# Two-layer gated linear-attention trunk with feed-forward and eight-expert mixture

A Trainium2 kernel in Tile, and a series of changes to it. Each change is traced through the code, then its result is given.

The kernel takes 256 tokens of width 1024, as two blocks of 128 partitions, through two mixer layers; a dense feed-forward net follows the first and a mixture of eight experts follows the second. `Stream` loads weights on the sync queue into slots of 8 KiB per partition and splits each unit into a high and a low part, and `mm3` forms each product on TensorE as three matmuls. Generators wrapped in `Task` are stepped between matmuls, so that normalisation, attention, routing and scatter work interleaves with the weight products. On-chip tiles share slots by tag: `s2` has ten slots of 2 KiB, and `psy` and `psw` have four PSUM slots each; once all slots of a tag are held, a later tile waits until an earlier one has had its last access. Experts gather their rows from the split tiles `x2` by one-hot matmuls, and a `tc.If` block serves experts that were given more than 128 tokens.

## The inputs

The reference program's inputs, by name, type and shape:

~~~text
x: float32 [1, 256, 1024]
w_in: float32 [2, 1024, 2576]
gm_ws: float32 [2, 4, 128, 128]
gm_bs: float32 [2, 4, 128]
gm_ln_g: float32 [2, 512]
gm_ln_b: float32 [2, 512]
gla_wa2: float32 [2, 16, 256]
gla_ba: float32 [2, 256]
gla_norm_g: float32 [2, 512]
w_out: float32 [2, 1024, 1024]
ln_mix_g: float32 [2, 1024]
ln_mix_b: float32 [2, 1024]
ffn_w_gate: float32 [1, 1024, 2816]
ffn_w_up: float32 [1, 1024, 2816]
ffn_w_down: float32 [1, 2816, 1024]
router_w: float32 [1, 1024, 8]
exp_w_gate: float32 [1, 8, 1024, 3584]
exp_w_up: float32 [1, 8, 1024, 3584]
exp_w_down: float32 [1, 8, 3584, 1024]
ln_ffn_g: float32 [2, 1024]
ln_ffn_b: float32 [2, 1024]
~~~

## The kernel

This version passes the check below. Parts that the changes do not touch are left out, as marked.

~~~python
from contextlib import ExitStack
import concourse.bass as bass
import concourse.tile as tile
from concourse import mybir
from concourse.masks import make_identity
from concourse._compat import with_exitstack
F32 = mybir.dt.float32
F32R = mybir.dt.float32r
I32 = mybir.dt.int32
AF = mybir.ActivationFunctionType
ALU = mybir.AluOpType
AX = mybir.AxisListType
P = 128
D = 1024
KT = D // P
DEPTH = 2
H = 4
FF = 2816
FE = 3584
NE = 8
ALPHA = float((2 * DEPTH) ** 0.25)
LN_EPS = 1e-5
RMS_EPS = 1e-6
TAU = 16.0
NS = 16
NX = 2
NR = 6
NC = 3
NQ = 5
NB2 = 10
NB1 = 7
NBT = 15
YH = 11
LEAD = 18
LEAD_E = 8
@with_exitstack
def trunk(ctx: ExitStack, tc: tile.TileContext, x, w_in, gm_ws, gm_bs, gm_ln_g, gm_ln_b, gla_wa2, gla_ba,
          gla_norm_g, w_out, ln_mix_g, ln_mix_b, ffn_g, ffn_u, ffn_d, router_w, exp_g, exp_u, exp_d,
          ln_ffn_g, ln_ffn_b, out):
    nc = tc.nc
    x = x[0]
    out = out[0]
    const = ctx.enter_context(tc.tile_pool(name="const", bufs=1))
    wt = ctx.enter_context(tc.tile_pool(name="wt", bufs=1))
    act = ctx.enter_context(tc.tile_pool(name="act", bufs=2))
    mix_only = ctx.enter_context(ExitStack())
    mix = mix_only.enter_context(tc.tile_pool(name="mix", bufs=1))
    ps_y = ctx.enter_context(tc.tile_pool(name="psy", bufs=4, space=bass.MemoryType.PSUM))
    ps_w = ctx.enter_context(tc.tile_pool(name="psw", bufs=4, space=bass.MemoryType.PSUM))
    def f4(name, dt=F32, shape=(P, D)):
        return act.tile(list(shape), dt, tag="f4", name=name, bufs=2)
    def s2(name, dt=F32, shape=(P, 512)):
        return act.tile(list(shape), dt, tag="s2", name=name, bufs=NB2)
    def s1(name, dt=F32, shape=(P, 256)):
        return mix.tile(list(shape), dt, tag="s1", name=name, bufs=NB1)
    def tiny(name, n, dt=F32):
        return act.tile([P, n], dt, tag="tiny", name=name, bufs=NBT, padded_shape=[P, 32])
    def psy(name, shape=(P, 512), dt=F32):
        return ps_y.tile(list(shape), dt, tag="y", name=name)
    def psw(name, shape=(P, 512), dt=F32):
        return ps_w.tile(list(shape), dt, tag="w", name=name)
    ctx.enter_context(tc.manual_schedule())
    xf = [f4(f"xin{tb}") for tb in range(2)]
    nc.sync.dma_start(xf[0], x[0:P, :])
    warm = const.tile([P, 1], F32, name="warm")
    nc.vector.memset(warm, 0.0)
    nc.scalar.activation(warm, warm, AF.Gelu)
    ident = const.tile([P, P], F32, name="ident")
    make_identity(nc, ident)
    tri = s2("tri")[:, 0:P]
    nc.gpsimd.memset(tri, 1.0 / TAU)
    nc.gpsimd.affine_select(tri, tri, pattern=[[1, P]], compare_op=ALU.is_ge, fill=0.0, base=0,
                            channel_multiplier=-1)
    nc.gpsimd.memset(tri[0:64, 64:128], 0.0)
    suf = s2("suf")[:, 0:P]
    nc.gpsimd.memset(suf, 1.0 / TAU)
    nc.gpsimd.affine_select(suf, suf, pattern=[[-1, P]], compare_op=ALU.is_ge, fill=0.0, base=-1,
                            channel_multiplier=1)
    nc.gpsimd.memset(suf[64:128, 0:64], 0.0)
    cmask = const.tile([P, 2], F32, name="cmask")
    nc.gpsimd.memset(cmask, 0.0)
    nc.gpsimd.memset(cmask[0:64, 0:1], 1.0)
    nc.gpsimd.memset(cmask[64:128, 1:2], 1.0)
    tri_r = mix.tile([P, P], F32R, name="tri_r")
    nc.vector.tensor_copy(tri_r, tri)
    suf_r = mix.tile([P, P], F32R, name="suf_r")
    nc.vector.tensor_copy(suf_r, suf)
    cind_r = const.tile([P, 2], F32R, name="cind_r")
    nc.vector.tensor_scalar(cind_r, cmask, 1.0 / TAU, None, op0=ALU.mult)
    mask_i = tri_r.bitcast(I32)
    mhalf = const.tile([P, 4], F32, name="mhalf")
    nc.gpsimd.memset(mhalf, -0.5)
    qbd = []
    scT = []
    for tb in range(2):
        t = mix.tile([P, 2, 2, P], F32, name=f"qbd{tb}")
        nc.gpsimd.memset(t, 0.0)
        qbd.append(t)
        t = mix.tile([P, H, P], F32, name=f"scT{tb}")
        nc.gpsimd.memset(t, 0.0)
        scT.append(t)
    idle = list(range(NS))
    room = [wt] * NS
    class Stream:
        def __init__(self):
            self.plan, self.index, self.parts, self.raw, self.held = [], {}, {}, {}, {}
            self.loaded = self.split = self.freed = 0
            self.hold = False
            self.now = self.at = 0
            self.lead, self.reserve = LEAD, NR
        def add(self, key, src, a, b, pieces=1, ticks=4):
            self.index[key] = len(self.plan)
            self.plan.append((src, a, b, pieces, self.at))
            self.at += ticks
        def cols(self, key, w, c0, n, pieces=(1, 1), ticks=None):
            v = w[:, c0:c0 + n].rearrange("(k p) n -> p k n", p=P)
            kk = 2048 // n
            for u in range(KT // kk):
                self.add((*key, u), v[:, u * kk:u * kk + kk, :], kk, n, pieces[u], ticks or kk)
        def rows(self, key, w, r0, ticks=4):
            self.add(key, w[r0:r0 + 256, :].rearrange("(k p) n -> p k n", p=P), 2, D, 1, ticks)
        def slot(self, name, dt, a, b):
            n = idle.pop(0)
            t = room[n].tile([P, 2048], dt, tag=f"w{n}", name=name)
            return t[:, 0:a * b].rearrange("p (a b) -> p a b", a=a), n
        def load(self):
            i = self.loaded
            src, a, b, pieces, _ = self.plan[i]
            self.raw[i] = r, _ = self.slot(f"r{i}", F32, a, b)
            n = a // pieces
            for q in range(0, a, n):
                nc.sync.dma_start(r[:, q:q + n, :], src[:, q:q + n, :])
            self.loaded += 1
        def convert(self):
            for _ in self.converting():
                pass
        def converting(self):
            i = self.split
            src, a, b, pieces, _ = self.plan[i]
            if i == self.loaded:
# ... lines 141 to 164 left out
        def get(self, key):
            i = self.index[key]
            while self.split <= i:
                self.convert()
            return self.parts[i]
        def free(self, key):
            assert self.index[key] == self.freed, (key, self.index[key], self.freed)
            self.parts.pop(self.freed)
            idle.extend(self.held.pop(self.freed))
            self.freed += 1
    W = Stream()
    class Task:
        def __init__(self, gen):
            self.gen, self.wait, self.over = gen, 0, False
            side.append(self)
            self.step()
        def step(self):
            try:
                self.wait = next(self.gen)
            except StopIteration:
                self.over = True
        def finish(self):
            while not self.over:
                self.step()
# ... lines 189 to 199 left out
    def mm3(ps, xh, xl, wh, wl, start, stop):
        nc.tensor.matmul(ps, xh, wh, start=start, stop=False)
        nc.tensor.matmul(ps, xh, wl, start=False, stop=False)
        nc.tensor.matmul(ps, xl, wh, start=False, stop=stop)
    def split(dst_h, dst_l, src):
        nc.scalar.activation(dst_h, src, AF.Copy)
        nc.vector.tensor_tensor(dst_l, src, dst_h.bitcast(F32), op=ALU.subtract)
    def bcast(v, n):
        return v.rearrange("(o n) -> o n", o=1).broadcast_to([P, n])
    def load_gb(g, b, nm):
        r = []
        for v, n in ((g, "g"), (b, "b")):
            r.append([])
            for hf in range(2):
                t = s2(f"{n}{nm}{hf}")
                nc.gpsimd.dma_start(t, bcast(v[hf * 512:hf * 512 + 512], 512))
                r[-1].append(t)
        return r
    def rsqrt(dst, src, eps, n):
        nc.vector.tensor_scalar(dst, src, eps, None, op0=ALU.add)
        nc.gpsimd.tensor_tensor(dst, dst, mhalf[:, 0:n], op=ALU.pow)
    def norm(y, st, gt, bt, nm):
        mv = tiny(f"mv{nm}", 2)
        nc.vector.bn_aggr(mv, st)
        rs = tiny(f"rs{nm}", 1)
        rsqrt(rs, mv[:, 1:2], LN_EPS, 1)
        for hf in range(2):
            s = slice(hf * 512, hf * 512 + 512)
            nc.vector.scalar_tensor_tensor(y[:, s], y[:, s], mv[:, 0:1], gt[hf], op0=ALU.subtract, op1=ALU.mult)
            nc.vector.scalar_tensor_tensor(y[:, s], y[:, s], rs, bt[hf], op0=ALU.mult, op1=ALU.add)
    def to_T(tb, nm, xT):
        xh = act.tile([P, KT, P], F32R, tag="xh", name=f"xh{nm}{tb}")
        xl = act.tile([P, KT, P], F32R, tag="xl", name=f"xl{nm}{tb}")
        xT[tb] = xh, xl
        for hf in range(2):
# ... lines 235 to 239 left out
            if hf == 0:
                yield 2
    def ln_T(py, tb, gb, nm, xT, lag, release):
        W.hold = True
        st = tiny(f"st{nm}{tb}", 12)
# ... lines 245 to 253 left out
        if release:
            W.hold = False
            W.pump()
    def boundary(mm, py, gb, nm, xT, release=True):
        W.lead = 100
        mm(0)
        W.lead = LEAD
        t0 = Task(ln_T(py, 0, gb, nm, xT, 8, False))
        mm(1)
        t0.finish()
        return Task(ln_T(py, 1, gb, nm, xT, 10, release))
    def products(keys, xT, n, nm, done, ready=None, paired=False):
        if paired:
            for i, key in enumerate(keys):
                ps = [psw(f"{nm}{i}{tb}") for tb in range(2)]
                for u in range(2):
                    wh, wl = W.get((*key, u))
                    for tb in range(2):
                        xh, xl = xT[tb]
                        for j in range(4):
                            k = 4 * u + j
                            mm3(ps[tb], xh[:, k, :], xl[:, k, :], wh[:, j, :], wl[:, j, :], k == 0, k == KT - 1)
                            tick()
                        if u == 1:
                            done(i, tb, ps[tb])
                    W.free((*key, u))
            return
        for tb in range(2):
            if tb == 1 and ready is not None:
                ready.finish()
            for i, key in enumerate(keys):
                p = psw(f"{nm}{i}{tb}")
                kk = 2048 // n
                for u in range(KT // kk):
                    wh, wl = W.get((*key, u))
                    xh, xl = xT[tb]
                    for j in range(kk):
                        k = u * kk + j
                        mm3(p[:, 0:n], xh[:, k, :], xl[:, k, :], wh[:, j, :], wl[:, j, :], k == 0, k == KT - 1)
                        tick()
                    if tb == 1:
                        W.free((*key, u))
                done(i, tb, p)
    def transposed_parts(sg, nm, kt):
        tp = psw(f"th{nm}", (P, 4, P))
        for j in range(kt):
            nc.tensor.transpose(tp[:, j, :], sg[:, j * P:(j + 1) * P], ident)
        ch = act.tile([P, 4, P], F32R, tag="ch", name=f"ch{nm}", bufs=4)
        cl = act.tile([P, 4, P], F32R, tag="cl", name=f"cl{nm}", bufs=4)
        split(ch[:, 0:kt, :], cl[:, 0:kt, :], tp[:, 0:kt, :])
        return ch, cl
    def row_mm(py, key, ck, cl, first, last):
        wh, wl = W.get(key)
        for j in range(2):
            for hf in range(2):
                s = slice(hf * 512, hf * 512 + 512)
                mm3(py[hf], ck[:, j, :], cl[:, j, :], wh[:, j, s], wl[:, j, s], first and j == 0, last and j == 1)
            tick(2)
    wa_h, wa_l, wa2 = [], [], []
    stage = const.tile([P, P], F32, name="stage")
    nc.gpsimd.memset(stage, 0.0)
    cols = const.tile([P, H * DEPTH], F32, name="cols")
    def column_vectors():
        stp = psy("stp", (P, P))
        nc.tensor.transpose(stp, stage, ident)
        nc.vector.tensor_copy(cols, stp[:, 0:H * DEPTH])
    def bs_col(l, h):
        return cols[:, H * l + h:H * l + h + 1]
    def small_weights(l, queue, lag):
        t = s2(f"wa{l}", F32, (P, KT, 16))
        queue.dma_start(t, w_in[l, :, 2560:2576].rearrange("(k p) n -> p k n", p=P))
        t2 = mix.tile([17, 256], F32, tag="wa2", name=f"wa2_{l}")
        queue.dma_start(t2[0:16, :], gla_wa2[l])
        queue.dma_start(t2[16:17, :], gla_ba[l:l + 1, :])
        th = mix.tile([P, KT, 16], F32R, tag="wah", name=f"wah{l}")
        tl = mix.tile([P, KT, 16], F32R, tag="wal", name=f"wal{l}")
        yield lag
        split(th, tl, t)
        wa_h.append(th)
        wa_l.append(tl)
        wa2.append(t2)
    rw_h = const.tile([P, KT, NE], F32R, name="rw_h")
    rw_l = const.tile([P, KT, NE], F32R, name="rw_l")
    def router_weights():
        t = s2("rw", F32, (P, KT, NE))
        nc.gpsimd.dma_start(t, router_w[0].rearrange("(k p) n -> p k n", p=P))
        yield 40
        split(rw_h, rw_l, t)
    def mixer_plan(l):
        if l == 0:
            W.cols(("qk", l), w_in[l], 1024, 512, (4, 2), 8)
            W.cols(("v", l), w_in[l], 1536, 512, ticks=8)
        else:
            W.cols(("qk", l), w_in[l], 1024, 512)
            W.cols(("v", l), w_in[l], 1536, 512)
            W.at += 16
        W.cols(("gv", l), w_in[l], 512, 512)
        W.cols(("gu", l), w_in[l], 0, 512)
        W.at += 16
        W.cols(("og", l), w_in[l], 2048, 512)
        W.at += 8
        W.rows(("wo", l, 0), w_out[l], 0, 8)
        for u in range(1, 4):
            W.rows(("wo", l, u), w_out[l], u * 256)
        W.at += 12
    def mixer_small(l, queue):
        gmg = s2(f"gmg{l}")
        gmb = s2(f"gmb{l}")
# ... lines 362 to 370 left out
    def mixer(l, xT, small, ready, nxT):
# ... lines 372 to 376 left out
        def gated(i, tb, p):
            if i == 0:
                tasks["gv", tb] = Task(gated_v(tb, p))
            else:
                tasks["gu", tb] = Task(gated_u(tb, p))
# ... lines 382 to 429 left out
        def attend(i, tb, p):
            if i == 0:
                pqk[tb] = p
            else:
                vs[tb] = s2(f"v{l}{tb}")
                nc.scalar.activation(vs[tb], p, AF.Copy)
        def attention():
            yield 5 if l else 14
            z = psy(f"z{l}", (P, 2, 256))
            for tb in range(2):
                if tb == 1:
                    yield 6
                    if ready is not None:
                        ready.finish()
                xh, xl = xT[tb]
                pa = psy(f"pa{l}{tb}", (16, P))
                for k in range(KT):
                    mm3(pa, wa_h[l][:, k, :], wa_l[l][:, k, :], xh[:, k, :], xl[:, k, :], k == 0, k == KT - 1)
                aT = s1(f"aT{l}{tb}", F32, (17, P))
                nc.gpsimd.memset(aT, 1.0)
                nc.vector.tensor_copy(aT[0:16, :], pa)
                yield 5
                nc.tensor.matmul(z[:, tb, :], aT, wa2[l], start=True, stop=True)
            e = s2(f"e{l}", F32, (P, 2, 256))
            lh = s2(f"lh{l}", F32R, (P, 2, 256))
            ll = s2(f"ll{l}", F32R, (P, 2, 256))
            nc.scalar.activation(e, z, AF.Abs)
            nc.scalar.activation(e, e, AF.Exp, scale=-1.0)
            nc.scalar.activation(e, e, AF.Ln, bias=1.0)
            nc.vector.scalar_tensor_tensor(e, z, 0.0, e, op0=ALU.min, op1=ALU.subtract)
            split(lh, ll, e)
            yield 12
            pd = psy(f"pd{l}", (P, 2, 4))
            ebss, einvs = [], []
            for tb in range(2):
                pb = psy(f"pb{l}{tb}")
                for i, m in enumerate((tri_r, suf_r)):
                    o = pb[:, i * 256:i * 256 + 256]
                    nc.tensor.matmul(o, m, lh[:, tb, :], start=True, stop=False)
                    nc.tensor.matmul(o, m, ll[:, tb, :], start=False, stop=True)
                for p in range(2):
                    o = pd[:, tb, p * 2:p * 2 + 2]
                    nc.tensor.matmul(o, lh[:, tb, p * P:p * P + P], cind_r, start=True, stop=False)
                    nc.tensor.matmul(o, ll[:, tb, p * P:p * P + P], cind_r, start=False, stop=True)
                ebs = s2(f"ebs{l}{tb}")
                nc.scalar.activation(ebs, pb, AF.Exp)
                einv = s1(f"einv{l}{tb}")
                nc.scalar.activation(einv, pb[:, 0:256], AF.Exp, scale=-1.0)
                ebss.append(ebs)
                einvs.append(einv)
            dec = tiny(f"dec{l}", 8)
            nc.scalar.activation(dec, pd.rearrange("p a b -> p (a b)"), AF.Exp)
            yield 3
            qks, kdms, kTs = [], [], []
            for tb in range(2):
                ebs = ebss[tb]
                nc.vector.scalar_tensor_tensor(ebs[:, 0:256], pqk[tb][:, 0:256], 0.125, ebs[:, 0:256],
                                               op0=ALU.mult, op1=ALU.mult)
                kdm = s2(f"kdm{l}{tb}", F32, (P, 2, 256))
                for c in range(2):
                    if tb == 1 and c == 1:
                        continue
                    nc.vector.scalar_tensor_tensor(kdm[:, c, :], pqk[tb][:, 256:512], cmask[:, c:c + 1],
                                                   ebs[:, 256:512], op0=ALU.mult, op1=ALU.mult)
                nc.vector.tensor_tensor(ebs[:, 256:512], pqk[tb][:, 256:512], einvs[tb], op=ALU.mult)
                qks.append(ebs)
                kdms.append(kdm)
            for tb in range(2):
                yield 4
                pt = psy(f"qkT{l}{tb}")
                for j in range(4):
                    nc.tensor.transpose(pt[:, j * P:(j + 1) * P], qks[tb][:, j * P:(j + 1) * P], ident)
                kT = s1(f"kT{l}{tb}", F32, (P, 2, P))
                nc.scalar.activation(kT.rearrange("p a b -> p (a b)"), pt[:, 256:512], AF.Copy)
                for hh in range(2):
                    r = slice(64 * hh, 64 * hh + 64)
                    nc.scalar.activation(qbd[tb][r, :, hh, :], pt[r, 0:256].rearrange("p (a b) -> p a b", a=2),
                                         AF.Copy)
                kTs.append(kT)
            S = [None] * 4
            for c in range(3):
# ... lines 511 to 533 left out
            for tb in range(2):
                yield 3
                po = psy(f"o{l}{tb}", (P, H, P))
                for h in range(H):
                    p, hh = divmod(h, 2)
                    for c in (2 * tb, 2 * tb + 1):
                        r = slice(64 * (c % 2), 64 * (c % 2) + 64)
                        nc.tensor.matmul(po[r, h, :], scT[tb][:, h, r], vs[tb][:, h * P:(h + 1) * P], start=True,
                                         stop=c == 0)
                        if c > 0:
                            nc.tensor.matmul(po[r, h, :], qbd[tb][:, p, hh, r], S[c][:, p, :], start=False, stop=True)
                sq = s2(f"sq{l}{tb}", F32, (P, H, P))
                nc.scalar.activation(sq, po, AF.Square)
                ms = tiny(f"ms{l}{tb}", 4)
                nc.vector.tensor_reduce(ms, sq, axis=AX.X, op=ALU.add)
                nc.vector.tensor_scalar(ms, ms, 1.0 / P, RMS_EPS, op0=ALU.mult, op1=ALU.add)
                nc.gpsimd.tensor_tensor(ms, ms, mhalf, op=ALU.pow)
                on = sq
                for h in range(H):
                    nc.vector.scalar_tensor_tensor(on[:, h, :], po[:, h, :], ms[:, h:h + 1],
                                                   ngb[:, h * P:(h + 1) * P], op0=ALU.mult, op1=ALU.mult)
                ons[tb] = on
        def out_gate(i, tb, p):
            tasks["og", tb] = Task(gate_o(tb, p))
        def gate_o(tb, p):
            sg = s2(f"sg{l}{tb}")
            nc.scalar.activation(sg, p, AF.Silu)
            tasks["att"].finish()
            nc.vector.tensor_tensor(sg, ons[tb].rearrange("p a b -> p (a b)"), sg, op=ALU.mult)
            yield 3
            cat[tb][1] = transposed_parts(sg, f"b{l}{tb}", 4)
        tasks["att"] = Task(attention())
        products([("qk", l), ("v", l)], xT, 512, f"qv{l}", attend, ready, l == 0)
        products([("gv", l), ("gu", l)], xT, 512, f"gm{l}", gated)
        products([("og", l)], xT, 512, f"og{l}", out_gate)
        if l == DEPTH - 1:
            mix_only.close()
            more = ctx.enter_context(tc.tile_pool(name="more", bufs=1))
            room.extend([more] * NX)
            idle.extend(range(NS, NS + NX))
        gb = load_gb(ln_mix_g[l], ln_mix_b[l], f"mix{l}")
        py = [[psy(f"wo{l}{tb}{hf}") for hf in range(2)] for tb in range(2)]
        def out_mm(u, tb):
            tasks["gu", tb].finish()
            if u >= 2:
                tasks["og", tb].finish()
            ch, cl = cat[tb][u // 2]
            s = slice(2 * (u % 2), 2 * (u % 2) + 2)
            row_mm(py[tb], ("wo", l, u), ch[:, s, :], cl[:, s, :], u == 0, u == 3)
            if tb == 1:
                W.free(("wo", l, u))
        out_mm(0, 0)
        out_mm(0, 1)
        return boundary(lambda tb: [out_mm(u, tb) for u in (1, 2, 3)], py, gb, f"m{l}", nxT,
                        l + 1 < DEPTH)
    def hidden(pg, pu, nm, n):
        sg = s2(f"sg{nm}")
        nc.scalar.activation(sg[:, 0:n], pg[:, 0:n], AF.Silu)
        nc.vector.tensor_tensor(sg[:, 0:n], pu[:, 0:n], sg[:, 0:n], op=ALU.mult)
        return sg
    GROUPS = [(c, min(512, FF - c)) for c in range(0, FF, 512)]
    def ffn_plan():
        for g, (c0, n) in enumerate(GROUPS):
            W.cols(("fg", g), ffn_g[0], c0, n)
            W.cols(("fu", g), ffn_u[0], c0, n)
            W.at += 16
            if 0 < g < len(GROUPS) - 1:
                for u in range(2):
                    W.rows(("fd", 2 * g - 2 + u), ffn_d[0], ((g - 1) * 2 + u) * 256, 8)
        for u in range(FF // 256 - 3, FF // 256):
            W.rows(("fd", u), ffn_d[0], u * 256)
        W.at += 12
    def ffn(xT, ready, nxT, between):
        nu = FF // 256
        py = [[psy(f"fy{tb}{hf}") for hf in range(2)] for tb in range(2)]
        hT = {}
        def down(u, tb):
            if (u // 2, tb, 0) in hT:
                hT[u // 2, tb, 0].finish()
            ch, cl = hT[u // 2, tb]
            s = slice(2 * (u % 2), 2 * (u % 2) + 2)
            row_mm(py[tb], ("fd", u), ch[:, s, :], cl[:, s, :], u == 0, u == nu - 1)
            if tb == 1:
                W.free(("fd", u))
        for g, (c0, n) in enumerate(GROUPS):
            pgs = {}
            def finish(tb, pu, g=g, n=n):
                sg = hidden(pgs[tb], pu, f"f{g}{tb}", n)
                yield 4
                hT[g, tb] = transposed_parts(sg, f"f{g}{tb}", n // P)
            def done(i, tb, p):
                if i == 0:
                    pgs[tb] = p
                else:
                    hT[g, tb, 0] = Task(finish(tb, p))
# ... lines 629 to 637 left out
    NG = FE // 512
# ... lines 639 to 651 left out
    def moe_constants():
        iota = const.tile([P, P], F32, name="iota")
        nc.gpsimd.iota(iota, pattern=[[1, P]], base=0, channel_multiplier=0, allow_small_or_imprecise_dtypes=True)
        pri = const.tile([P, NE], F32, name="pri")
        nc.gpsimd.iota(pri, pattern=[[-1, NE]], base=NE, channel_multiplier=0, allow_small_or_imprecise_dtypes=True)
        ut = const.tile([P, P], F32, name="ut")
        nc.gpsimd.memset(ut, 1.0)
        nc.gpsimd.affine_select(ut, ut, pattern=[[1, P]], compare_op=ALU.is_ge, fill=0.0, base=-1,
                                channel_multiplier=-1)
        ones = const.tile([P, P], F32, name="ones")
        nc.gpsimd.memset(ones, 1.0)
        ecst = const.tile([P, 2], F32, name="ecst")
        nc.gpsimd.memset(ecst, 2.718281828459045)
        return iota, pri, ut, ones, ecst
    def moe(xT, ready, consts):
        iota, pri, ut, ones, ecst = consts
        lg = const.tile([P, 2, NE], F32, name="lg")
        plt = psy("plt", (P, 2, NE))
        lTs = []
        def logits(tb):
            xh, xl = xT[tb]
            pl = psy(f"lg{tb}", (NE, P))
            for k in range(KT):
                mm3(pl, rw_h[:, k, :], rw_l[:, k, :], xh[:, k, :], xl[:, k, :], k == 0, k == KT - 1)
            lT = s2(f"lT{tb}", F32, (NE, P))
            nc.scalar.activation(lT, pl, AF.Copy)
            lTs.append(lT)
        def bc(t):
            return t.to_broadcast([P, 2, NE])
        pri_b = pri.unsqueeze(1).to_broadcast([P, 2, NE])
        def first_max(src, nm):
            m = const.tile([P, 2, 1], F32, name=f"m{nm}")
            nc.vector.tensor_reduce(m, src, axis=AX.X, op=ALU.max)
            q = const.tile([P, 2, NE], F32, name=f"q{nm}")
            nc.vector.tensor_tensor(q, src, bc(m), op=ALU.is_equal)
            nc.vector.tensor_tensor(q, q, pri_b, op=ALU.mult)
            r = const.tile([P, 2, 1], F32, name=f"r{nm}")
            nc.vector.tensor_reduce(r, q, axis=AX.X, op=ALU.max)
            nc.vector.tensor_tensor(q, q, bc(r), op=ALU.is_equal)
            return m, q
        sel = const.tile([P, 2, NE], F32, name="sel")
        rk = const.tile([P, 2, NE], F32, name="rk")
        gates = const.tile([P, 2, NE], F32, name="gates")
        cnt_i = const.tile([P, 1], I32, name="cnt_i")
        x2 = [[None, None], [None, None]]
        def parts_of_x(tb):
            for part in range(2):
                x2[tb][part] = [s2(f"x2{part}{tb}{hf}", F32R) for hf in range(2)]
            for hf in range(2):
                split(x2[tb][0][hf], x2[tb][1][hf], xf[tb][:, hf * 512:hf * 512 + 512])
        def routing():
            yield 2
            logits(0)
            yield 14
            ready.finish()
            parts_of_x(0)
            logits(1)
            parts_of_x(1)
            yield 2
            for tb in range(2):
                nc.tensor.transpose(plt[:, tb, :], lTs[tb], ident[0:NE, 0:NE])
            nc.vector.tensor_copy(lg, plt)
            m1, oh1 = first_max(lg, "1")
            lg2 = const.tile([P, 2, NE], F32, name="lg2")
            nc.vector.scalar_tensor_tensor(lg2, oh1, -3.0e38, lg, op0=ALU.mult, op1=ALU.add)
            m2, oh2 = first_max(lg2, "2")
            nc.vector.tensor_tensor(sel, oh1, oh2, op=ALU.add)
            W.pump(1, 100)
            yield 6
            pr = psy("pr", (P, 2, NE))
            nc.tensor.matmul(pr[:, 0, :], ut, sel[:, 0, :], start=True, stop=True)
            nc.tensor.matmul(pr[:, 1, :], ut, sel[:, 1, :], start=True, stop=False)
            nc.tensor.matmul(pr[:, 1, :], ones, sel[:, 0, :], start=False, stop=True)
            pc = psy("pc", (P, NE))
            for tb in range(2):
                nc.tensor.matmul(pc, ones, sel[:, tb, :], start=tb == 0, stop=tb == 1)
            nc.vector.scalar_tensor_tensor(rk, pr, 1.0, sel, op0=ALU.add, op1=ALU.mult)
            nc.vector.tensor_scalar(rk, rk, -1.0, None, op0=ALU.add)
            experts[0].one_hot()
            W.pump(1, 100)
            yield 3
            yield from experts[0].gather()
            W.hold = False
            yield 60
            cnt = const.tile([P, 1], F32, name="cnt")
            nc.vector.tensor_reduce(cnt, pc, axis=AX.X, op=ALU.max)
            nc.vector.tensor_copy(cnt_i, cnt)
            w12 = const.tile([P, 2, 2], F32, name="w12")
            dl = const.tile([P, 2], F32, name="dl")
            nc.vector.tensor_tensor(dl, m2[:, :, 0], m1[:, :, 0], op=ALU.subtract)
            nc.gpsimd.tensor_tensor(dl, ecst, dl, op=ALU.pow)
            nc.vector.tensor_scalar(w12[:, 0, :], dl, 1.0, None, op0=ALU.add)
            nc.vector.reciprocal(w12[:, 0, :], w12[:, 0, :])
            nc.vector.tensor_tensor(w12[:, 1, :], dl, w12[:, 0, :], op=ALU.mult)
            for tb in range(2):
                nc.vector.tensor_scalar(gates[:, tb, :], oh1[:, tb, :], w12[:, 0, tb:tb + 1], None, op0=ALU.mult)
                nc.vector.scalar_tensor_tensor(gates[:, tb, :], oh2[:, tb, :], w12[:, 1, tb:tb + 1], gates[:, tb, :],
                                               op0=ALU.mult, op1=ALU.add)
                nc.vector.tensor_scalar(xf[tb], xf[tb], ALPHA, None, op0=ALU.mult)
        class Expert:
            def __init__(self, nm, rank, gate):
                self.nm, self.rank, self.gate = nm, rank, gate
                self.hT = {}
            def one_hot(self):
                nm = self.nm
                self.oh = act.tile([P, 2, P], F32R, tag="oh", name=f"oh{nm}")
                for tb in range(2):
                    nc.vector.tensor_scalar(self.oh[:, tb, :], iota, self.rank(tb), None, op0=ALU.is_equal)
            def pick(self, p, src):
                for j in range(4):
                    n = 0
                    for tb in range(2):
                        for part in range(2):
                            nc.tensor.matmul(p[:, j, :], src(tb, part, j), self.oh[:, tb, :], start=n == 0,
                                             stop=n == 3)
                            n += 1
            def gather_from_scratch(self):
                self.one_hot()
                yield 4
                yield from self.gather()
            def gather(self):
# ... lines 773 to 776 left out
                self.pt = act.tile([P, 2, P], F32R, tag="pt", name=f"pt{nm}")
                nc.scalar.activation(self.pt, tp, AF.Copy)
                xh = act.tile([P, KT, P], F32R, tag="xh", name=f"exh{nm}")
                xl = act.tile([P, KT, P], F32R, tag="xl", name=f"exl{nm}")
                self.x = xh, xl
                for hf in range(2):
                    p = psw(f"gx{nm}{hf}", (P, 4, P))
                    self.pick(p, lambda tb, part, j: x2[tb][part][hf][:, j * P:(j + 1) * P])
                    split(xh[:, hf * 4:hf * 4 + 4, :], xl[:, hf * 4:hf * 4 + 4, :], p)
                    if hf == 0:
                        yield 2
            def product(self, units, nm):
                xh, xl = self.x
                p = psw(nm)
                for u, ((wh, wl), free) in enumerate(units):
                    for j in range(4):
                        k = 4 * u + j
                        mm3(p, xh[:, k, :], xl[:, k, :], wh[:, j, :], wl[:, j, :], k == 0, k == KT - 1)
                        tick()
                    free()
                return p
            def finish(self, g, pg, pu):
                sg = hidden(pg, pu, f"e{self.nm}{g}", 512)
                yield YH
                self.hT[g] = transposed_parts(sg, f"e{self.nm}{g}", 4)
            def down(self, g, units):
                if g == 0:
                    self.y = [psy(f"ey{self.nm}{hf}") for hf in range(2)]
                ch, cl = self.hT[g]
                for u, ((wh, wl), free) in enumerate(units):
                    for j in range(2):
                        k = 2 * u + j
                        for hf in range(2):
                            s = slice(hf * 512, hf * 512 + 512)
                            mm3(self.y[hf], ch[:, k, :], cl[:, k, :], wh[:, j, s], wl[:, j, s],
                                g == 0 and k == 0, g == NG - 1 and k == 3)
                        tick(2)
                    free()
            def scatter(self):
                yp = []
                for hf in range(2):
                    yh = act.tile([P, 512], F32R, tag="ch", name=f"yh{self.nm}{hf}", bufs=4)
                    yl = act.tile([P, 512], F32R, tag="cl", name=f"yl{self.nm}{hf}", bufs=4)
                    split(yh, yl, self.y[hf])
                    yp.append((yh, yl))
                yield 3
                for hf in range(2):
                    yh, yl = yp[hf]
                    s = slice(hf * 512, hf * 512 + 512)
                    for tb in range(2):
                        p = (psw, psy)[hf](f"sc{self.nm}{hf}{tb}")
                        nc.tensor.matmul(p, self.pt[:, tb, :], yh, start=True, stop=False)
                        nc.tensor.matmul(p, self.pt[:, tb, :], yl, start=False, stop=True)
                        nc.vector.scalar_tensor_tensor(xf[tb][:, s], p, self.gate(tb), xf[tb][:, s],
                                                       op0=ALU.mult, op1=ALU.add)
                    yield 2
        def stream(keys):
            for key in keys:
                yield W.get(key), lambda: W.free(key)
        experts = [Expert(str(e), lambda tb, e=e: rk[:, tb, e:e + 1], lambda tb, e=e: gates[:, tb, e:e + 1])
                   for e in range(NE)]
        pgs = {}
        first = [None, None]
        tasks = {}
        def first_done(i, tb, p):
            if i == 0:
                pgs[tb] = p
                return
            sg = hidden(pgs[tb], p, f"e0_{tb}", 512)
            first[tb] = [act.tile([P, 512], F32R, tag=t, name=f"{t}e{tb}", bufs=4) for t in ("ch", "cl")]
            split(*first[tb], sg)
        W.reserve = NQ
        tasks["route"] = Task(routing())
        products([("eg", 0, 0), ("eu", 0, 0)], xT, 512, "e0", first_done, ready)
        while W.hold:
            tasks["route"].step()
        W.lead, W.reserve = LEAD_E, NC
        def first_hidden():
            yield 4
            p = psw("gh", (P, 4, P))
            experts[0].pick(p, lambda tb, part, j: first[tb][part][:, j * P:(j + 1) * P])
            ch = act.tile([P, 4, P], F32R, tag="ch", name="che0f", bufs=4)
            cl = act.tile([P, 4, P], F32R, tag="cl", name="cle0f", bufs=4)
            split(ch, cl, p)
            experts[0].hT[0] = ch, cl
        prev = (experts[0], 0)
        hidden_tasks = {}
        for e, ex in enumerate(experts):
            for g in range(NG):
# ... lines 866 to 878 left out
                if pgr == NG - 1:
                    Task(px.scatter())
                prev = (ex, g)
                hidden_tasks[e, g] = task
                if g == NG - 3 and e + 1 < NE:
                    tasks["gather", e + 1] = Task(experts[e + 1].gather_from_scratch())
        gb, _ = W.slot("gb", F32, 2, D)
        for i, v in enumerate((ln_ffn_g[1], ln_ffn_b[1])):
            nc.sync.dma_start(gb[:, i, :], bcast(v, D))
        px, pgr = prev
        hidden_tasks[NE - 1, NG - 1].finish()
        px.down(pgr, stream([("ed", int(px.nm), pgr, u) for u in range(2)]))
        Task(px.scatter()).finish()
        most = nc.values_load(cnt_i[0:1, 0:1], min_val=0, max_val=2 * P)
        with tc.If(most > P):
            num = const.tile([P, 1], F32, name="num")
            nc.vector.memset(num, 0.0)
            eid = const.tile([P, NE], F32, name="eid")
            nc.vector.tensor_scalar(eid, pri, -1.0, float(NE), op0=ALU.mult, op1=ALU.add)
            with tc.For_i(0, NE) as ei:
                mine = tiny("mine", NE)
                nc.vector.tensor_scalar(mine, eid, num, None, op0=ALU.is_equal)
                rg = tiny("rg", 4)
                for i, t in enumerate((rk, gates)):
                    for tb in range(2):
# ... lines 904 to 908 left out
                def w(t):
                    return t[0, bass.ds(ei, 1)].rearrange("o a b -> (o a) b")
                def units(plan):
                    own = Stream()
                    plan(own)
                    for key in list(own.index):
                        yield own.get(key), lambda: own.free(key)
                def cols_of(t, g):
                    return units(lambda o: o.cols((), w(t), g * 512, 512))
                def rows_of(g):
                    return units(lambda o: [o.rows((u,), w(exp_d), (g * 2 + u) * 256) for u in range(2)])
                ex = Expert("z", lambda tb: rg[:, tb:tb + 1], lambda tb: rg[:, 2 + tb:3 + tb])
                Task(ex.gather_from_scratch()).finish()
                for g in range(NG):
                    pg = ex.product(cols_of(exp_g, g), f"egz{g}")
                    pu = ex.product(cols_of(exp_u, g), f"euz{g}")
                    Task(ex.finish(g, pg, pu)).finish()
                    ex.down(g, rows_of(g))
                Task(ex.scatter()).finish()
        return [[gb[:, i, hf * 512:hf * 512 + 512] for hf in range(2)] for i in range(2)]
    mixer_plan(0)
    ffn_plan()
    mixer_plan(1)
    moe_plan()
    W.load()
    nc.sync.dma_start(xf[1], x[P:2 * P, :])
    W.load()
    wa = small_weights(0, nc.sync, 0)
    next(wa)
    W.load()
    for l in range(DEPTH):
        nc.sync.dma_start(stage[H * l:H * l + H, :], gm_bs[l])
    small = mixer_small(0, nc.sync)
    pre = psy("pre", (P, P))
    for _ in range(14):
        nc.tensor.transpose(pre, ident, ident)
# ... lines 945 to 954 left out
    W.convert()
    for _ in wa:
        pass
    W.pump()
    nxT = [None, None]
    ready = mixer(0, xT, small, None, nxT)
    xT, nxT = nxT, [None, None]
    def small_of_1():
        small.append(mixer_small(1, nc.gpsimd))
    small = []
    ready = ffn(xT, ready, nxT, {0: lambda: Task(small_weights(1, nc.gpsimd, 40)), 1: lambda: Task(router_weights()),
                                 2: small_of_1})
    xT, nxT = nxT, [None, None]
    ready = mixer(1, xT, small[0], ready, nxT)
    consts = moe_constants()
    gb = moe(nxT, ready, consts)
    for tb in range(2):
        st = tiny(f"stz{tb}", 12)
        for hf in range(2):
            nc.vector.bn_stats(st[:, hf * 6:hf * 6 + 6], xf[tb][:, hf * 512:hf * 512 + 512])
        norm(xf[tb], st, *gb, f"z{tb}")
        for hf in range(2):
            s = slice(hf * 512, hf * 512 + 512)
            nc.sync.dma_start(out[tb * P:(tb + 1) * P, s], xf[tb][:, s])
_INS = ['x', 'w_in', 'gm_ws', 'gm_bs', 'gm_ln_g', 'gm_ln_b', 'gla_wa2', 'gla_ba', 'gla_norm_g', 'w_out',
        'ln_mix_g', 'ln_mix_b', 'ffn_w_gate', 'ffn_w_up', 'ffn_w_down', 'router_w', 'exp_w_gate', 'exp_w_up',
        'exp_w_down', 'ln_ffn_g', 'ln_ffn_b']
def kernel(**inputs):
    import numpy as np
# ... lines 984 to 987 left out
    for name in _INS:
        a = np.ascontiguousarray(inputs[name])
        arrays[f"in_{name}"] = a
        args.append(nc.dram_tensor(f"in_{name}", a.shape, mybir.dt.from_np(a.dtype), kind="ExternalInput").ap())
    args.append(nc.dram_tensor("out_0", (1, 256, D), F32, kind="ExternalOutput").ap())
# ... lines 993 to 997 left out
~~~

## The check

Each version is built for the chip and then run in the instruction-level simulator with its race detector on. The run must end, and the outputs must be finite and agree with the reference within bounds. A version can fail by a data race (a PSUM bank conflict among them), a semaphore race, a deadlock, NaN or inf, wrong values, a read of memory that it has not written, or a refusal by the build. The simulator fills memory that was never written with NaN and refuses most reads of bytes that still belong to an earlier tile. Tile gives a tile its slot at its first write; tiles of one tag take their slots in the order in which the code first writes them, while other ready work may be reordered; a deadlock over slots is found when the kernel is built.

## Change 1, to the kernel above

This one passes the check and is taken as given; a later change starts from it.

~~~diff
--- before.py
+++ after.py
@@ -22,15 +22,14 @@
 LN_EPS = 1e-5
 RMS_EPS = 1e-6
 TAU = 16.0
-NS = 16
+NS = 15
 NX = 2
 NR = 6
 NC = 3
 NQ = 5
-NB2 = 10
+NB2 = 13
 NB1 = 7
 NBT = 15
-YH = 11
 LEAD = 18
 LEAD_E = 8
 @with_exitstack
@@ -451,13 +450,14 @@
                 yield 5
                 nc.tensor.matmul(z[:, tb, :], aT, wa2[l], start=True, stop=True)
             e = s2(f"e{l}", F32, (P, 2, 256))
+            la = s2(f"la{l}", F32, (P, 2, 256))
             lh = s2(f"lh{l}", F32R, (P, 2, 256))
             ll = s2(f"ll{l}", F32R, (P, 2, 256))
             nc.scalar.activation(e, z, AF.Abs)
             nc.scalar.activation(e, e, AF.Exp, scale=-1.0)
             nc.scalar.activation(e, e, AF.Ln, bias=1.0)
-            nc.vector.scalar_tensor_tensor(e, z, 0.0, e, op0=ALU.min, op1=ALU.subtract)
-            split(lh, ll, e)
+            nc.vector.scalar_tensor_tensor(la, z, 0.0, e, op0=ALU.min, op1=ALU.subtract)
+            split(lh, ll, la)
             yield 12
             pd = psy(f"pd{l}", (P, 2, 4))
             ebss, einvs = [], []
@@ -483,16 +483,17 @@
             qks, kdms, kTs = [], [], []
             for tb in range(2):
                 ebs = ebss[tb]
-                nc.vector.scalar_tensor_tensor(ebs[:, 0:256], pqk[tb][:, 0:256], 0.125, ebs[:, 0:256],
+                qk = s2(f"qkd{l}{tb}")
+                nc.vector.scalar_tensor_tensor(qk[:, 0:256], pqk[tb][:, 0:256], 0.125, ebs[:, 0:256],
                                                op0=ALU.mult, op1=ALU.mult)
+                nc.vector.tensor_tensor(qk[:, 256:512], pqk[tb][:, 256:512], einvs[tb], op=ALU.mult)
                 kdm = s2(f"kdm{l}{tb}", F32, (P, 2, 256))
                 for c in range(2):
                     if tb == 1 and c == 1:
                         continue
                     nc.vector.scalar_tensor_tensor(kdm[:, c, :], pqk[tb][:, 256:512], cmask[:, c:c + 1],
                                                    ebs[:, 256:512], op0=ALU.mult, op1=ALU.mult)
-                nc.vector.tensor_tensor(ebs[:, 256:512], pqk[tb][:, 256:512], einvs[tb], op=ALU.mult)
-                qks.append(ebs)
+                qks.append(qk)
                 kdms.append(kdm)
             for tb in range(2):
                 yield 4
@@ -548,7 +549,7 @@
                 nc.vector.tensor_reduce(ms, sq, axis=AX.X, op=ALU.add)
                 nc.vector.tensor_scalar(ms, ms, 1.0 / P, RMS_EPS, op0=ALU.mult, op1=ALU.add)
                 nc.gpsimd.tensor_tensor(ms, ms, mhalf, op=ALU.pow)
-                on = sq
+                on = s2(f"on{l}{tb}", F32, (P, H, P))
                 for h in range(H):
                     nc.vector.scalar_tensor_tensor(on[:, h, :], po[:, h, :], ms[:, h:h + 1],
                                                    ngb[:, h * P:(h + 1) * P], op0=ALU.mult, op1=ALU.mult)
@@ -566,11 +567,6 @@
         products([("qk", l), ("v", l)], xT, 512, f"qv{l}", attend, ready, l == 0)
         products([("gv", l), ("gu", l)], xT, 512, f"gm{l}", gated)
         products([("og", l)], xT, 512, f"og{l}", out_gate)
-        if l == DEPTH - 1:
-            mix_only.close()
-            more = ctx.enter_context(tc.tile_pool(name="more", bufs=1))
-            room.extend([more] * NX)
-            idle.extend(range(NS, NS + NX))
         gb = load_gb(ln_mix_g[l], ln_mix_b[l], f"mix{l}")
         py = [[psy(f"wo{l}{tb}{hf}") for hf in range(2)] for tb in range(2)]
         def out_mm(u, tb):
@@ -673,7 +669,7 @@
             pl = psy(f"lg{tb}", (NE, P))
             for k in range(KT):
                 mm3(pl, rw_h[:, k, :], rw_l[:, k, :], xh[:, k, :], xl[:, k, :], k == 0, k == KT - 1)
-            lT = s2(f"lT{tb}", F32, (NE, P))
+            lT = s1(f"lT{tb}", F32, (NE, P))
             nc.scalar.activation(lT, pl, AF.Copy)
             lTs.append(lT)
         def bc(t):
@@ -797,7 +793,7 @@
                 return p
             def finish(self, g, pg, pu):
                 sg = hidden(pg, pu, f"e{self.nm}{g}", 512)
-                yield YH
+                yield 13
                 self.hT[g] = transposed_parts(sg, f"e{self.nm}{g}", 4)
             def down(self, g, units):
                 if g == 0:
@@ -824,7 +820,7 @@
                     yh, yl = yp[hf]
                     s = slice(hf * 512, hf * 512 + 512)
                     for tb in range(2):
-                        p = (psw, psy)[hf](f"sc{self.nm}{hf}{tb}")
+                        p = psw(f"sc{self.nm}{hf}{tb}")
                         nc.tensor.matmul(p, self.pt[:, tb, :], yh, start=True, stop=False)
                         nc.tensor.matmul(p, self.pt[:, tb, :], yl, start=False, stop=True)
                         nc.vector.scalar_tensor_tensor(xf[tb][:, s], p, self.gate(tb), xf[tb][:, s],
@@ -843,7 +839,7 @@
                 pgs[tb] = p
                 return
             sg = hidden(pgs[tb], p, f"e0_{tb}", 512)
-            first[tb] = [act.tile([P, 512], F32R, tag=t, name=f"{t}e{tb}", bufs=4) for t in ("ch", "cl")]
+            first[tb] = s2(f"sh{tb}", F32R), s2(f"sl{tb}", F32R)
             split(*first[tb], sg)
         W.reserve = NQ
         tasks["route"] = Task(routing())
@@ -882,9 +878,6 @@
                 hidden_tasks[e, g] = task
                 if g == NG - 3 and e + 1 < NE:
                     tasks["gather", e + 1] = Task(experts[e + 1].gather_from_scratch())
-        gb, _ = W.slot("gb", F32, 2, D)
-        for i, v in enumerate((ln_ffn_g[1], ln_ffn_b[1])):
-            nc.sync.dma_start(gb[:, i, :], bcast(v, D))
         px, pgr = prev
         hidden_tasks[NE - 1, NG - 1].finish()
         px.down(pgr, stream([("ed", int(px.nm), pgr, u) for u in range(2)]))
@@ -925,7 +918,6 @@
                     Task(ex.finish(g, pg, pu)).finish()
                     ex.down(g, rows_of(g))
                 Task(ex.scatter()).finish()
-        return [[gb[:, i, hf * 512:hf * 512 + 512] for hf in range(2)] for i in range(2)]
     mixer_plan(0)
     ffn_plan()
     mixer_plan(1)
@@ -967,7 +959,8 @@
     xT, nxT = nxT, [None, None]
     ready = mixer(1, xT, small[0], ready, nxT)
     consts = moe_constants()
-    gb = moe(nxT, ready, consts)
+    moe(nxT, ready, consts)
+    gb = load_gb(ln_ffn_g[1], ln_ffn_b[1], "ffn1")
     for tb in range(2):
         st = tiny(f"stz{tb}", 12)
         for hf in range(2):
~~~

## Change 2, to the kernel above

~~~diff
--- before.py
+++ after.py
@@ -30,7 +30,7 @@
 NB2 = 10
 NB1 = 7
 NBT = 15
-YH = 11
+YH = 13
 LEAD = 18
 LEAD_E = 8
 @with_exitstack
@@ -797,7 +797,7 @@
                 return p
             def finish(self, g, pg, pu):
                 sg = hidden(pg, pu, f"e{self.nm}{g}", 512)
-                yield YH
+                yield 13
                 self.hT[g] = transposed_parts(sg, f"e{self.nm}{g}", 4)
             def down(self, g, units):
                 if g == 0:
@@ -824,7 +824,7 @@
                     yh, yl = yp[hf]
                     s = slice(hf * 512, hf * 512 + 512)
                     for tb in range(2):
-                        p = (psw, psy)[hf](f"sc{self.nm}{hf}{tb}")
+                        p = psw(f"sc{self.nm}{hf}{tb}")
                         nc.tensor.matmul(p, self.pt[:, tb, :], yh, start=True, stop=False)
                         nc.tensor.matmul(p, self.pt[:, tb, :], yl, start=False, stop=True)
                         nc.vector.scalar_tensor_tensor(xf[tb][:, s], p, self.gate(tb), xf[tb][:, s],
@@ -843,7 +843,7 @@
                 pgs[tb] = p
                 return
             sg = hidden(pgs[tb], p, f"e0_{tb}", 512)
-            first[tb] = [act.tile([P, 512], F32R, tag=t, name=f"{t}e{tb}", bufs=4) for t in ("ch", "cl")]
+            first[tb] = s2(f"sh{tb}", F32R), s2(f"sl{tb}", F32R)
             split(*first[tb], sg)
         W.reserve = NQ
         tasks["route"] = Task(routing())
~~~

The change takes the `first` parts of expert 0 from `s2` instead of the `ch` and `cl` tags, sends every scatter product through `psw`, and lengthens the wait in `finish` to 13. Two things are to be checked: whether ten `s2` slots hold `x2`, `sg` and the `first` tiles live together, and whether the four `psw` slots come free in first-write order when `scatter` interleaves with the products.

`parts_of_x` writes eight `s2` tiles, four per `tb`. `routing` reaches both calls after `yield 2` and `yield 14`, and the `tb` 0 pass of `products` makes 2 x 8 ticks before `first_done` forms `sg`. The other two slots hold `lT0` and `lT1` until the transposes into `plt` read them; then `sg` and `sh0` take those. In `split`, `nc.vector.tensor_tensor(dst_l, src, dst_h.bitcast(F32), op=ALU.subtract)` makes the first write of `sl0`, an eleventh tile for ten slots.

That instruction itself reads `sg` and `sh0`, so neither leaves before it runs. The `x2` tiles are read by the `gather` of every expert. The `xh` tag has two slots, so expert 2's `xh` waits for an earlier expert's products, and these leave `psw` only through `hidden`, whose `sg` is an `s2` tile written after `sl0`. The circle is closed.

The `psw` place holds: the running product `pg`, the tile of `transposed_parts` and a step's two scatter tiles are four, and each scatter tile is read by the next vector line. The slots of `s2` deadlock.

Verdict: it deadlocks.

Result: the version deadlocked.

~~~text
DeadlockException: Deadlock detected!
Tile r73_3382 (needed by I-3383, InstDMACopy from kernel.py::132) is waiting for a slot of tag 'w15' of pool 'wt' (bufs=1); all of that tag's slots are held by r65_3005.
Tile sl0_3337 (needed by I-3339, InstTensorTensor from kernel.py::206) is waiting for a slot of tag 's2' of pool 'act' (bufs=10); all of that tag's slots are held by sge0_0_3333, sh0_3336, x2000_3290, x2001_3291, x2010_3325, x2011_3326, x2100_3292, x2101_3293, x2110_3327, x2111_3328.
If the tiles on a line above must be live at the same time, raise bufs= for their tag or give some of them another tag.
  line 993, in kernel: with tile.TileContext(nc) as tc:
~~~

## Change 3, to the kernel above

~~~diff
--- before.py
+++ after.py
@@ -30,7 +30,7 @@
 NB2 = 10
 NB1 = 7
 NBT = 15
-YH = 11
+YH = 13
 LEAD = 18
 LEAD_E = 8
 @with_exitstack
@@ -206,13 +206,13 @@
         nc.vector.tensor_tensor(dst_l, src, dst_h.bitcast(F32), op=ALU.subtract)
     def bcast(v, n):
         return v.rearrange("(o n) -> o n", o=1).broadcast_to([P, n])
-    def load_gb(g, b, nm):
+    def load_gb(g, b, nm, queue=nc.gpsimd):
         r = []
         for v, n in ((g, "g"), (b, "b")):
             r.append([])
             for hf in range(2):
                 t = s2(f"{n}{nm}{hf}")
-                nc.gpsimd.dma_start(t, bcast(v[hf * 512:hf * 512 + 512], 512))
+                queue.dma_start(t, bcast(v[hf * 512:hf * 512 + 512], 512))
                 r[-1].append(t)
         return r
     def rsqrt(dst, src, eps, n):
@@ -882,9 +882,7 @@
                 hidden_tasks[e, g] = task
                 if g == NG - 3 and e + 1 < NE:
                     tasks["gather", e + 1] = Task(experts[e + 1].gather_from_scratch())
-        gb, _ = W.slot("gb", F32, 2, D)
-        for i, v in enumerate((ln_ffn_g[1], ln_ffn_b[1])):
-            nc.sync.dma_start(gb[:, i, :], bcast(v, D))
+        gb = load_gb(ln_ffn_g[1], ln_ffn_b[1], "ffn1", nc.sync)
         px, pgr = prev
         hidden_tasks[NE - 1, NG - 1].finish()
         px.down(pgr, stream([("ed", int(px.nm), pgr, u) for u in range(2)]))
@@ -925,7 +923,7 @@
                     Task(ex.finish(g, pg, pu)).finish()
                     ex.down(g, rows_of(g))
                 Task(ex.scatter()).finish()
-        return [[gb[:, i, hf * 512:hf * 512 + 512] for hf in range(2)] for i in range(2)]
+        return gb
     mixer_plan(0)
     ffn_plan()
     mixer_plan(1)
~~~

The change loads the final gains and biases into four `s2` tiles through `load_gb` on the sync queue, at the point where `W.slot` supplied `gb`, and raises `YH` to 13. Two things are to be checked: whether `s2` has slots for these tiles beside `x2` and `sg` through the `tc.If` block, and whether the longer wait leaves each `hT` entry ready before `down` reads it.

`load_gb` makes four `s2` tiles, in the order `gffn10`, `gffn11`, `bffn10`, `bffn11`. At that line the eight `x2` tiles are still live, because `Task(ex.gather_from_scratch()).finish()` inside `tc.If` reads them through `pick`. The last expert's `sg` holds a ninth slot until its transposes are done. Once they are, the two gain tiles hold the two slots that remain, and `bffn10` is an eleventh live tile for ten slots.

The gain tiles are read only by `norm`, after `moe` returns. The `x2` tiles wait for the `tc.If` block, which is scheduled as one unit and contains `ex.finish`. There `hidden` writes an `sg`, an `s2` tile whose first write comes after those of `bffn10` and `bffn11`. So `bffn10` waits for the block, and the block waits for `bffn10`.

The longer wait does no harm at the last group: `Task.finish` steps while `not self.over`, whatever `self.wait` is, and `hidden_tasks[NE - 1, NG - 1].finish()` stands before `px.down`. The build stops on the `s2` slots.

Verdict: it deadlocks.

Result: the version deadlocked.

~~~text
DeadlockException: Deadlock detected!
Tile bffn10_10734 (needed by I-10735, InstDMACopy from kernel.py::215) is waiting for a slot of tag 's2' of pool 'act' (bufs=10); all of that tag's slots are held by gffn10_10730, gffn11_10732, x2000_3290, x2001_3291, x2010_3325, x2011_3326, x2100_3292, x2101_3293, x2110_3327, x2111_3328.
If the tiles on a line above must be live at the same time, raise bufs= for their tag or give some of them another tag.
  line 991, in kernel: with tile.TileContext(nc) as tc:
~~~

## Change 4, on top of change 1

~~~diff
--- before.py
+++ after.py
@@ -27,7 +27,7 @@
 NR = 6
 NC = 3
 NQ = 5
-NB2 = 13
+NB2 = 12
 NB1 = 7
 NBT = 15
 LEAD = 18
@@ -567,6 +567,11 @@
         products([("qk", l), ("v", l)], xT, 512, f"qv{l}", attend, ready, l == 0)
         products([("gv", l), ("gu", l)], xT, 512, f"gm{l}", gated)
         products([("og", l)], xT, 512, f"og{l}", out_gate)
+        if l == DEPTH - 1:
+            mix_only.close()
+            more = ctx.enter_context(tc.tile_pool(name="more", bufs=1))
+            room.extend([more] * NX)
+            idle.extend(range(NS, NS + NX))
         gb = load_gb(ln_mix_g[l], ln_mix_b[l], f"mix{l}")
         py = [[psy(f"wo{l}{tb}{hf}") for hf in range(2)] for tb in range(2)]
         def out_mm(u, tb):
@@ -669,7 +674,7 @@
             pl = psy(f"lg{tb}", (NE, P))
             for k in range(KT):
                 mm3(pl, rw_h[:, k, :], rw_l[:, k, :], xh[:, k, :], xl[:, k, :], k == 0, k == KT - 1)
-            lT = s1(f"lT{tb}", F32, (NE, P))
+            lT = s2(f"lT{tb}", F32, (NE, P))
             nc.scalar.activation(lT, pl, AF.Copy)
             lTs.append(lT)
         def bc(t):
~~~

The change lowers `s2` to twelve slots, again closes `mix` in the last mixer and opens `more` for `NX` extra weight slots, and returns `lT` to `s2`. Two things are to be checked: whether no access to a `mix` tile remains pending when `more` reuses its bytes, and whether twelve `s2` slots hold `x2`, `sg` and both pairs of `first` tiles at their peak.

`Task.__init__` calls `self.step()`, and the first step of `gate_o` runs `tasks["att"].finish()` before its `yield 3`. So when `products([("og", l)], ...)` returns, `attention` has issued all its accesses to `qbd`, `scT`, `kT` and `tri_r`. `lT` no longer comes from `s1`, so no later line writes a `mix` tile. `more` can take those bytes.

`parts_of_x` fills eight `s2` slots that every expert's `gather` reads. `first_done` for `tb` 0 leaves `sh0` and `sl0`, ten in all; its `sg` goes, and so do both `lT` after the transposes into `plt`. For `tb` 1, `sg` is the eleventh and `sh1` the twelfth. `split` then needs `sl1`, a thirteenth, in the instruction that reads this `sg`.

`first_hidden` picks all four `first` tiles in each of its four columns, so it cannot release three of them without `sl1`. Expert 0's next `hidden` needs an `s2` tile after `sl1`; without it expert 0 keeps its `xh`, one of two slots, and the later gathers never release `x2`. Twelve slots deadlock.

Verdict: it deadlocks.

Result: the version deadlocked.

~~~text
DeadlockException: Deadlock detected!
Tile sl1_3503 (needed by I-3505, InstTensorTensor from kernel.py::205) is waiting for a slot of tag 's2' of pool 'act' (bufs=12); all of that tag's slots are held by sge0_1_3499, sh0_3344, sh1_3502, sl0_3345, x2000_3298, x2001_3299, x2010_3333, x2011_3334, x2100_3300, x2101_3301, x2110_3335, x2111_3336.
Tile r80_3582 (needed by I-3583, InstDMACopy from kernel.py::131) is waiting for a slot of tag 'w12' of pool 'wt' (bufs=1); all of that tag's slots are held by r69_3151.
If the tiles on a line above must be live at the same time, raise bufs= for their tag or give some of them another tag.
  line 991, in kernel: with tile.TileContext(nc) as tc:
~~~
